# A change to a kernel

A Trainium2 kernel in raw Bass. Each change is traced through the code before it is run; then its result is given, and at the end why.

## The inputs

From the reference program:

~~~python
D_MODEL = 1024
BATCH = 1
SEQ = 256
DEPTH = 1
HEAD_DIM = 64
NSA_HEADS = 8
NSA_KV = 2
SWA_HEADS = 8
SWA_KV = 1
CMP_STRIDE = 16
CMP_LEN = 2 * CMP_STRIDE
CMP_HIDDEN = 256
SEL_LEN = 64
SEL_TOPN = 16
SEL_LOCAL = 2
NSA_WINDOW = 512
SWA_WINDOW = 128
Q_BLOCK = 128
D_FF = 2816
ROPE_THETA = 10000.0
RMS_EPS = 1e-6
FFN_HALF = 0.5
NEG_INF = -1e30
FORCE = 1e9
NSA_Q_W = NSA_HEADS * HEAD_DIM
NSA_KV_W = NSA_KV * HEAD_DIM
NSA_GATE_W = 3 * NSA_HEADS
SWA_Q_W = SWA_HEADS * HEAD_DIM
SWA_KV_W = SWA_KV * HEAD_DIM
IN_WIDTHS = (NSA_Q_W, NSA_KV_W, NSA_KV_W, NSA_KV_W, NSA_KV_W, NSA_KV_W, NSA_KV_W, NSA_GATE_W,
             SWA_Q_W, SWA_KV_W, SWA_KV_W, D_MODEL, D_MODEL)
DEPTH_2 = 2
MLA_HEADS = 8
MLA_NOPE = 64
MLA_ROPE = 32
MLA_V = 64
MLA_Q_RANK = 768
MLA_KV_RANK = 256
DSA_HEADS = 4
DSA_DIM = 64
IDX_HEADS = 8
IDX_DIM = 32
DSA_TOPK_MAX = 256
RET_HEADS = 4
RET_DK = 64
RET_DV = 64
RET_CHUNK = 128
D_FF_2 = 4 * D_MODEL
EPS = 1e-6
SPLITS = MLA_COLS + DSA_COLS + RET_COLS
def setup_inputs(seed=0):
    out = dict(first_inputs(seed))
    for name, value in second_inputs(seed + 1).items():
        if name != "x":
            out[name + "_2"] = value
    return out
def setup_inputs(seed=0):
    import zlib
    import numpy as np
    out = dict(_drawn_inputs(seed))
    spreads = {}
    factors = {'norm_ffn1': 3.27,
     'norm_mix': 4.522,
     'cmp_pe_k': 6.981,
     'swa_sinks': 3.746,
     'norm_ffn2': 3.803,
     'g_q_2': 6.716,
     'g_kv_2': 3.404,
     'g_ret_2': 2.904}
    for name, (base, spread) in spreads.items():
        noise = np.random.default_rng([zlib.crc32(name.encode()), seed]).standard_normal(out[name].shape)
        drawn = base * np.exp(spread * noise) if base else spread * noise
        out[name] = jnp.asarray(drawn.astype(out[name].dtype))
    for name, factor in factors.items():
        out[name] = (out[name] * factor).astype(out[name].dtype)
    return out
~~~

## The kernel

This version passes the check below. Parts that the changes do not touch are left out, as marked.

~~~python
import numpy as np
import concourse.bass as bass
from concourse import mybir
from contextlib import ExitStack
P = 128
T = 256
NT = T // P
D = 1024
KD = D // P
HD = 64
RING = 3
BODY = 6
SPLIT = 3
SLAB = 2048
FF1 = 2816 // T
FF2 = 4096 // T
NCMP = T // 16 - 1
CP = 16
NEG = -1e30
TAKEN = -3e38
MLA_Q = 96
# ... lines 22 to 32 left out
GROW, _at = {}, 0
for _name, _n in GAINS:
# ... lines 35 to 43 stand in the diff
        out[name] = (at, n)
        at += n
# ... lines 46 to 48 left out
C2, NC2 = columns(CONST2)
def constants():
    c1, c2 = np.zeros((P, NC1), np.float32), np.zeros((P, NC2), np.float32)
    def put(name, value):
        where, (at, n) = (c1, C1[name]) if name in C1 else (c2, C2[name])
        where[:value.shape[0], at:at + n] = value
    def perm(half, first=0):
        m = np.zeros((P, P), np.float32)
        for c in range(first, P):
            if (c // half) % 2 == 0:
                m[c + half, c] = -1.0
            else:
                m[c - half, c] = 1.0
        return m
# ... lines 63 to 69 stand in the diff
        return (np.arange(T, dtype=np.float32)[None, :] * inv(half)[rows % half][:, None]).astype(np.float64)
    rows = np.arange(P)
# ... lines 72 to 80 left out
    put("cmp_vis", np.concatenate([s.astype(np.float32) for s in seen], 1))
    put("cos_a", np.cos(angles(32, rows)))
# ... lines 83 to 91 stand in the diff
             for g in gamma]
    put("decay", np.concatenate(decay, 1))
    return c1, c2
def schedule():
# ... lines 96 to 99 left out
    scores, turned, weighted = in_rounds(0, [(a, t) for a in ("slc", "win", "swa") for t in range(NT)])
# ... lines 101 to 113 left out
    for l in (1, 2):
        n = 2 + 2 * l
        S += [("split", n), ("proj", l, "qi"), ("root", n), ("proj", l, "misc"), ("proj", l, "cq0"),
# ... lines 117 to 133 stand in the diff
              ("pv", l, "mla", 1, 1), ("t", l, "mla", 1, 3), ("pv", l, "mla", 1, 2), ("pv", l, "mla", 1, 3), ("o", l, "mla", 1)]
        S += [("mixt", l, 0), ("mixt", l, 1)] + [("wout", l, n) for n in range(4)]
        S += [("split", 3 + 2 * l), ("root", 3 + 2 * l), ("stat", 3 + 2 * l), ("ffn2", l)]
    S += [("norm", 8)]
    return S
HEADS = {"slc": 8, "win": 8, "swa": 8, "dsa": 4, "mla": 8}
# ... lines 140 to 155 stand in the diff
    def outputs(job):
        return [("pv", l) + job] + ([("o", l) + job[:2]] if job[2] == last[job[:2]] else [])
    return ([[("s", l) + job for job in jobs] for jobs in turns], [[("t", l) + job for job in jobs] for jobs in turns],
            [[st for job in jobs for st in outputs(job)] for jobs in turns])
def attention(l, tiles, fill, ahead):
    scores, turned, weighted = in_rounds(l, tiles)
# ... lines 162 to 166 left out
        before = weighted[n - 1] if n else []
# ... lines 168 to 180 left out
def two_blocks(nc, A, const1, const2, out):
    f32, f32r, bf16, i32 = mybir.dt.float32, mybir.dt.float32r, mybir.dt.bfloat16, mybir.dt.int32
    ALU, ACT, AX = mybir.AluOpType, mybir.ActivationFunctionType, mybir.AxisListType
    STEPS = schedule()
    ctx = ExitStack()
    with ctx:
        def sb(name, shape, dt=f32):
            return ctx.enter_context(nc.sbuf_tensor(name, shape, dt))
        def sem(name):
            return ctx.enter_context(nc.semaphore(name))
        raw = sb("raw", [P, RING, SLAB])
# ... lines 192 to 194 left out
        work = sb("work", [P, KD, T])
# ... lines 196 to 200 left out
        ones = sb("ones", [P, P])
# ... lines 202 to 205 left out
        xs = sb("xs", [P, 2, 512])
        xs1 = sb("xs1", [P, 1, T])
        turn_c, turn_s = sb("turn_c", [P, 2, 512]), sb("turn_s", [P, 512])
        probs, probsT = sb("probs", [P, 4, 512]), sb("probsT", [P, 2, 512])
        negm, dsink, esink = sb("negm", [P, 4, 8]), sb("dsink", [P, 2, 8]), sb("esink", [P, 2, 8])
        rsum, coef, rinv8 = sb("rsum", [P, 8, 2, 8]), sb("coef", [P, 8]), sb("rinv8", [P, 8])
        gates = sb("gates", [P, NT, 24])
# ... lines 213 to 218 stand in the diff
        ssq, mean, root, rfin = sb("ssq", [P, 2, NT]), sb("mean", [P, NT]), sb("root", [P, NT]), sb("rfin", [P, NT])
        gkT = sb("gkT", [P, 2, 2, CP])
# ... lines 221 to 223 left out
        scr = sb("scr", [P, 9728])
        def region(at, *shape):
            n = int(np.prod(shape))
            ap = scr[:, at:at + n]
            if len(shape) == 2:
                ap = ap.rearrange("p (a b) -> p a b", a=shape[0])
            if len(shape) == 3:
                ap = ap.rearrange("p (a b c) -> p a b c", a=shape[0], b=shape[1])
            return ap
        sig_gate = region(0, 16, T)
# ... lines 234 to 242 stand in the diff
        vsl, vwn, svt = region(6912, 2, P), region(7168, 2, P), region(7424, 2, HD)
        o_sum = region(7552, 2, NT, 512)
# ... lines 245 to 251 stand in the diff
        krR = region(7312, 1, T)
        mix = region(7568, 2, D)
        by_feature = region(7568, T)
        rvt = sb("rvt", [P, 2, T])
        rgt = sb("rgt", [P, 2, T])
        cmp_h = rgt[0:2 * NCMP, :, :]
        o_tmp = turn_s
        selb = sb("selb", [P, NT, T], bf16)
        score = probsT
        wflat = work[:, :, :].rearrange("p a b -> p (a b)")
        x2 = wflat[:, 0:1024].rearrange("p (v g t) -> p v g t", v=2, g=2)[:, :, :, :]
        xpe = wflat[:, 1024:1024 + 480]
        vblk = wflat[:, 1536:2048]
        gain_tok = wflat[:, 0:D]
        yout = raw[:, 0, :].rearrange("p (t f) -> p t f", t=NT)
        gain_rows = scr[:, 8600:8728]
        cmp_e = turn_c[:, 0, 0:256].rearrange("p (t c) -> p t c", t=2)
        cmp_p = turn_c[:, 1, 0:256].rearrange("p (t c) -> p t c", t=2)
# ... lines 270 to 276 stand in the diff
                at, n = C1[name]
                return cst[0:rows, at:at + n]
            at, n = C2[name]
            return tables[0:rows, at:at + n]
        decay = con("decay").rearrange("p (h b q) -> p h b q", h=4, b=2)
        bank = [ctx.enter_context(nc.psum_tensor(f"bank{i}", [P, 512], f32)) for i in range(8)]
        acc = bank[0:4]
        raw_ready = [sem(f"raw_ready{i}") for i in range(RING)]
# ... lines 285 to 298 left out
        r_ready, tab_ready = sem("r_ready"), sem("tab_ready")
        acc_full = sem("acc_full")
        norm_h, norm_l = sem("norm_h"), sem("norm_l")
        silu_ready, hid_ready, hidh_ready, hidl_ready = sem("silu_ready"), sem("hid_ready"), sem("hidh_ready"), sem("hidl_ready")
        turnc_ready, rope_done = sem("turnc_ready"), sem("rope_done")
        sink_seen, exp_done, pv_done, o_free = sem("sink_seen"), sem("exp_done"), sem("pv_done"), sem("o_free")
        xpe_ready, xpeh_ready, xpel_ready = sem("xpe_ready"), sem("xpeh_ready"), sem("xpel_ready")
        cs_ready, cexp_ready, cp_ready = sem("cs_ready"), sem("cexp_ready"), sem("cp_ready")
        merged, sig_ready = sem("merged"), sem("sig_ready")
# ... lines 308 to 314 stand in the diff
        oc_ready, ot_hi, ot_lo = sem("oc_ready"), sem("ot_hi"), sem("ot_lo")
        half_in, half_hi, half_lo = [sem(f"half_in{i}") for i in range(RING)], sem("half_hi"), sem("half_lo")
        y_weighed = sem("y_weighed")
        y_ready, y_out = [sem(f"y_ready{i}") for i in range(3)], [sem(f"y_out{i}") for i in range(3)]
        slabs, SL = [], {}
        RAWC, _fill = [], [0] * RING
        def slab(key, loads=1):
            s = len(slabs)
            SL[key] = s
            slabs.append(key)
            _fill[s % RING] += 16 * loads
            RAWC.append(_fill[s % RING])
        idle, _small, _turned = [False], [0], [0]
        JOB = {}
        READY = {}
# ... lines 330 to 332 left out
        def job(key, b=None, freed_by=None, of_slab=False):
# ... lines 334 to 350 left out
            if freed_by is None:
                _free[b] += 1
# ... lines 353 to 359 stand in the diff
        hcount = [0]
        HN = {}
        NB, nh = {}, [0]
        RN, TB = {}, {}
# ... lines 364 to 366 left out
        BEFORE = {}
        def bring(key, units, buf):
            BEFORE[key] = BUFUSE.get(buf, [])
            for u in units:
                XSC[u] = (key, buf)
            BUFUSE[buf] = list(units)
        for st in STEPS:
# ... lines 374 to 419 left out
            elif kind == "proj":
# ... lines 421 to 435 left out
                elif name in ("nq0", "nq1", "sq0", "sq1"):
                    bring(st, [(0, name)], {"nq0": 1, "nq1": 0, "sq0": 1, "sq1": 1}[name])
                elif name in ("qi", "aq", "rk", "rq"):
# ... lines 439 to 447 stand in the diff
                    job(st + (n,))
            elif kind == "ukvv":
                for n in range(2, 4):
                    job(("ukv", st[1], n), of_slab=(n == 3))
# ... lines 452 to 459 stand in the diff
                job(st, of_slab=True)
# ... lines 461 to 533 left out
        IDX = [(t, [j, j + 4]) for t in range(NT) for j in range(4)]
        PREV = {st[1]: prev for prev, st in zip(STEPS, STEPS[1:]) if st[0] in ("split", "norm")}
        PREV[1] = ("ffn1", 0)
        def gain(n, k):
            at = NGAIN + k if n == 4 else GROW[NORM_GAIN[n][0]] + NORM_GAIN[n][1] + k
# ... lines 539 to 546 stand in the diff
            if frees:
# ... lines 548 to 553 left out
        def await_bank(eng, key):
            eng.wait_ge(*READY[key])
            return bank[JOB[key][0]]
        def freed(key):
            return bank_free[JOB[key][0]]
        def free_count(key):
            b, frees = JOB[key]
            return bank_free[b], frees + 1
        def rank_gain(l, k):
# ... lines 563 to 569 stand in the diff
        def wl(s):
            return w_lo[:, s % SPLIT, :]
        def halves(ap):
            return ap.rearrange("p (a t) -> p a t", a=2)
# ... lines 574 to 576 left out
            return [(st + (b,), 4 * b, st[2]) for b in range(2)]
# ... lines 578 to 584 stand in the diff
                    "nq0": (src, 2, P, "perm64", c64, nqT[:, 0:2]), "nq1": (src, 2, P, "perm64", c64, nqT[:, 2:4]),
                    "sq0": (src, 2, P, "perm64", c64, sqT[:, 0:2]), "sq1": (src, 2, P, "perm64", c64, sqT[:, 2:4]),
# ... lines 587 to 596 stand in the diff
            tok = slice(t * P, t * P + P)
            if a in ("slc", "win"):
                r = slice(64 * (h // 4), 64 * (h // 4) + 64)
                return nqT[r, h % 4, tok], kT[r, 0 if a == "slc" else 1, :]
            if a == "swa":
                r = slice(64 * (h % 2), 64 * (h % 2) + 64)
                return sqT[r, h // 2, tok], skT[r, 0, :]
# ... lines 604 to 610 stand in the diff
            if a == "swa":
                return svt[:, blk, :]
# ... lines 613 to 615 left out
        def mask_of(a, t):
            if a == "dsa":
                return selb[:, t, 0:P * (t + 1)]
            at = 256 if a == "swa" else 0
            return masks[:, at + 128:at + 256] if t == 0 else masks[:, at:at + 256]
# ... lines 621 to 624 left out
        def load_slab(sp, s):
# ... lines 626 to 648 left out
            elif kind in ("wa", "wb"):
                name = "w_branch_a" if kind == "wa" else "w_branch_b"
                src = A[name][0].rearrange("(k p) (n c) -> n p k c", p=P, c=512)[key[1]]
            elif kind == "wout":
# ... lines 653 to 659 stand in the diff
                for k in range(2):
                    for v in range(2):
                        sp.dma_start(dst[:, k, v], src[k, v]).then_inc(raw_ready[slot], 16)
                return
            k = src.shape[1]
            dst = raw[:, slot, 0:k * src.shape[2]].rearrange("p (k c) -> p k c", k=k)
            sp.dma_start(dst, src).then_inc(raw_ready[slot], 16)
        def width(s):
# ... lines 668 to 674 stand in the diff
            return w.rearrange("(k p) (i c) -> i p k c", p=P, c=256)
        def rows(kind, f):
# ... lines 677 to 680 left out
        def _(sp):
# ... lines 682 to 684 left out
            def load_halves(s):
                src = cols(slabs[s][0], 0)[slabs[s][2]]
                for half, done in enumerate((half_in[s], raw_ready[s])):
                    dst = raw[:, s, 1024 * half:1024 * half + 1024].rearrange("p (k c) -> p k c", k=4)
# ... lines 689 to 756 left out
        def _(pool):
# ... lines 758 to 766 left out
            def scaled(l, name, table, r):
                for dst, src in zip(tab[l][name], table):
                    nc.gpsimd.tensor_tensor(dst, src, r, ALU.mult).then_inc(tab_ready, 1)
            def add_up(a, b):
                return nc.gpsimd.tensor_tensor(sq[:, a, :], sq[:, a, :], sq[:, b, :], ALU.add)
            def stepped_by(ins):
                ins.then_inc(pool_step, 1)
                stepped[0] += 1
                pool.wait_ge(pool_step, stepped[0])
            for st in STEPS:
                if st == ("split", 4):
                    pool.wait_ge(gain_in, 16)
                    pool.wait_ge(norm_h, NB[st] + 8)
                    pool.wait_ge(sq_ready, SQ[4] + 4)
                    for q in range(4):
                        nc.gpsimd.tensor_tensor(quarter(q), quarter(q), gain_tok[:, 512 * (q // 2):512 * (q // 2) + 512], ALU.mult)\
                            .then_inc(gained, 1)
                if st[0] == "stat":
                    n = st[1]
                    if n == 1:
                        pool.wait_ge(r_ready, RN[st] + 1)
                        pool.wait_ge(trig, 2)
                        scaled(0, "64", (cos_p[:, :], sin_p[:, :]), rstd[:, 0, :])
                if st[0] == "tables":
                    _, l, name = st
# ... lines 792 to 798 stand in the diff
                    for name in (("cq0", "cq1"), ("cq2",), ("ckv",))[n]:
                        pool.wait_ge(*free_count(("proj", l, name)))
                    if n == 0:
                        stepped_by(add_up(slice(0, 2), slice(2, 4)))
                    elif n == 1:
                        stepped_by(add_up(slice(0, 2), slice(4, 6)))
# ... lines 805 to 813 stand in the diff
                    pool.wait_ge(*free_count(XSC[st[1:]][0]))
                    pool.wait_ge(tab_ready, table_count(*st[1:]))
                    if r >= 2:
                        pool.wait_ge(rope_done, r - 1)
                    if st[2] == "kc":
                        o = turn_c[:, r % 2, 0:32].rearrange("p (g c) -> p g c", g=2)[:, :, 0:NCMP]
                        i = xs1[:, 0, 0:32].rearrange("p (g c) -> p g c", g=2)[:, :, 0:NCMP]
                        c = cos[:, 31:T:16].unsqueeze(1).to_broadcast([P, 2, NCMP])
                    else:
# ... lines 823 to 836 stand in the diff
            act.dma_start(gain_rows[0:KD, :], A["norm_ffn1"][0].rearrange("(r c) -> r c", c=P)).then_inc(gain0_in, 16)
            act.dma_start(pos_i, A["positions"][0:1, :].to_broadcast([P, T])).then_inc(pos_in, 16)
            nxt = [0]
            def split(s, it=0, free=True):
                act.wait_ge(raw_ready[s % RING], RAWC[s] + 16 * (BODY // RING) * it)
# ... lines 842 to 876 left out
            for st in STEPS:
# ... lines 878 to 998 left out
                elif kind == "proj":
# ... lines 1000 to 1010 left out
                    elif name == "vv":
                        for t in range(NT):
                            for i, dst in enumerate((vsl, vwn)):
                                c = t * T + i * P
                                last = nc.scalar.activation(dst[:, t, :], pb[:, c:c + P], ACT.Copy, scale=rtok[:, 0, t:t + 1])
                        last.then_inc(freed(st), 1)
                    elif name == "misc":
                        for r in range(0, P, 64):
                            nc.scalar.activation(xs[r:r + 64, 0, 0:T], pb[0:64, 0:T], ACT.Copy)
                        for r in range(0, P, 32):
# ... lines 1021 to 1028 stand in the diff
                            last = nc.scalar.activation((rvt if name == "rv" else rgt)[:, t, :], pb[:, t * T:t * T + T],
                                                        ACT.Copy if name == "rv" else ACT.Silu, scale=rtok[:, 0, t:t + 1])
                        last.then_inc(freed(st), 1)
                    elif name in ("cq0", "cq1", "cq2", "ckv"):
                        if name == "ckv":
                            act.wait_ge(r_ready, RN[("stat", 2 + 2 * l)] + 1)
                        k = 2 * ("cq0", "cq1", "cq2", "ckv").index(name)
                        nc.scalar.activation(sq[:, k:k + 2, :], halves(pb[:, :]), ACT.Square)
                        for i in range(2):
                            last = nc.scalar.activation(on_hi[:, k + i, :], pb[:, i * T:i * T + T], ACT.Copy, scale=rank_gain(l, k + i))
                        last.then_inc(ot_hi, 1)
                    else:
                        buf = XSC[(l, "k" if name == "kk" else name)][1]
                        scale = 0.125 if name in ("nq0", "nq1", "sq0", "sq1", "aq", "rk") else 1.0
                        nc.scalar.activation(xs[:, buf, :], pb[:, :], ACT.Copy, scale=scale).then_inc(freed(st), 1)
                        if l == 1 and name == "aq":
                            for t in range(NT):
                                nc.scalar.activation(res[:, t, :], res[:, t, :], ACT.Copy, scale=rfin[:, t:t + 1]).then_inc(h_scaled, 1)
# ... lines 1047 to 1057 stand in the diff
                    act.wait_ge(rank_col, st[1])
                    for t in range(NT):
                        key = ("ukv", st[1], 2 + t)
                        pb = await_bank(act, key)
                        nc.scalar.activation(vm[:, t, :], pb[:, :], ACT.Copy, scale=rcol[:, 0, 1, t:t + 1]).then_inc(freed(key), 1)
# ... lines 1063 to 1150 left out
        def _(dve):
            V = nc.vector
            chain = [0]
            def link(ins):
                ins.then_inc(dve_step, 1)
                chain[0] += 1
                dve.wait_ge(dve_step, chain[0])
# ... lines 1158 to 1226 left out
                V.tensor_copy(identb[:, :], con("ident")).then_inc(setup, 1)
# ... lines 1228 to 1231 left out
                link(V.tensor_scalar(ang, turns, con("inv64"), None, ALU.mult))
# ... lines 1233 to 1254 left out
            for st in STEPS:
# ... lines 1256 to 1308 left out
                        last = V.tensor_scalar(diag[:, t, :], con("ident"), rtok[:, 0, t:t + 1], None, ALU.mult)
# ... lines 1310 to 1378 left out
                elif kind in ("proj", "uq"):
# ... lines 1380 to 1383 left out
                    if kind == "proj" and st[2] == "kcvc":
                        pb = await_bank(dve, st)
                        for v in range(2):
                            for g in range(2):
                                rows_, t0 = slice(64 * g, 64 * g + 64), v * T
                                V.tensor_tensor(x2[0:64, v, g, :], pb[rows_, t0:t0 + T], rstd[rows_, 0, :], ALU.mult)
                                last = V.tensor_tensor(x2[64:128, v, g, 0:T - 1], pb[rows_, t0 + 1:t0 + T], rstd[rows_, 0, 1:T], ALU.mult)
                        last.then_inc(freed(st), 1)
                    if kind == "proj" and st in OT:
# ... lines 1393 to 1395 left out
                        for i in range(2):
                            last = V.scalar_tensor_tensor(on_lo[:, k + i, :], pb[:, i * T:i * T + T], rank_gain(st[1], k + i),
                                                          on_hi[:, k + i, :].bitcast(f32), ALU.mult, ALU.subtract)
                        last.then_inc(freed(st), 1)
                elif kind == "gate":
                    ahead(SL[st])
                    pb = await_bank(dve, st)
                    V.tensor_tensor(sig_gate[:, 2 * st[1]:2 * st[1] + 2, :], halves(pb[:, :]), r2(), ALU.mult).then_inc(freed(st), 1)
                elif kind == "ukv":
# ... lines 1405 to 1415 stand in the diff
                    pb = await_bank(dve, st)
# ... lines 1417 to 1457 left out
                elif kind == "s":
                    _, l, a, t, g = st
                    q, nk = ATT[st[1:]], P * (t + 1)
                    heads = groups(a, t)[g]
                    nh, buf = len(heads), q % 4
# ... lines 1463 to 1465 left out
                    if a == "dsa":
                        dve.wait_ge(retv_done, l)
# ... lines 1468 to 1474 stand in the diff
                        hs = slice(heads[0], heads[-1] + 1, 2)
                        dve.wait_ge(*free_count(st))
                        link(V.tensor_tensor(negm[:, buf, 0:nh], negm[:, buf, 0:nh], nsink[:, hs], ALU.min))
                        V.tensor_tensor(dsink[:, t, hs], negm[:, buf, 0:nh], sink[:, hs], ALU.add).then_inc(sink_seen, 1)
# ... lines 1479 to 1556 left out
                elif kind == "topk":
                    _, l, t, r0, r1 = st
                    nk = P * (t + 1)
# ... lines 1560 to 1563 left out
                    if r1 == TOP_ROUNDS:
                        part = score[:, t, 256:256 + nk]
                        link(V.tensor_scalar(part, sc, 0.75 * TAKEN, NEG, ALU.is_gt, ALU.mult))
                        V.tensor_tensor(selb[:, t, 0:nk], part, con("causal")[:, 256 - nk:256], ALU.add).then_inc(sel_ready, 1)
                elif kind == "rank":
                    pb = await_bank(dve, st)
                    by_token = rtok[:, 0:1, :].to_broadcast([P, 2, NT])
                    link(V.tensor_tensor(rcol[:, 0, :, :], pb[:, 0:2 * NT].rearrange("p (n t) -> p n t", n=2), by_token, ALU.mult))
                    V.tensor_tensor(rcol[:, 0, :, :], rcol[:, 0, :, :], by_token, ALU.mult).then_inc(rank_mean, 1)
# ... lines 1573 to 1585 stand in the diff
                    pb = await_bank(dve, st)
                    if n < 2:
                        V.tensor_tensor(halves(probs[:, n, :]), halves(pb[:, :]), con("decay").rearrange("p (h q) -> p h q", h=4)[:, n::2, :],
                                        ALU.mult).then_inc(freed(st), 1)
                    else:
                        V.tensor_tensor(probs[:, 2, :].rearrange("p (h q) -> p h q", h=4)[:, n - 2::2, :],
                                        pb[:, 0:T].rearrange("p (h q) -> p h q", h=2), decay[:, n - 2::2, 0, :], ALU.mult).then_inc(freed(st), 1)
# ... lines 1593 to 1648 left out
        def _(pe):
# ... lines 1650 to 1677 left out
            def features(out, s, wide, c0, n, K=KD, k0=0, xn=xn):
                return group(out, K, lambda k, lo: w(s, lo)[:, k * wide + c0:k * wide + c0 + n], lambda k, lo: xn(k0 + k, lo))
# ... lines 1680 to 1696 left out
                        mm = nc.tensor.transpose(pb[:, (k % 2) * T + t * P:(k % 2) * T + t * P + P], res[:, t, k * P:k * P + P], con("ident"))
# ... lines 1698 to 1774 left out
            for st in STEPS:
# ... lines 1776 to 1846 left out
                elif kind == "uq":
                    if st[2] == 0:
                        for name in ("cq0", "cq1", "cq2", "ckv"):
                            pe.wait_ge(*free_count(("proj", st[1], name)))
# ... lines 1851 to 1858 stand in the diff
                    weights(s)
# ... lines 1860 to 1871 left out
                elif kind == "rope":
                    src, n, nrow, perm, _, _ = rotation(*st[1:])
# ... lines 1874 to 1916 left out
                elif kind == "s":
                    _, l, a, t, g = st
                    r = next(r for r in rounds(a, t) if g in r)
                    if g != r[0]:
# ... lines 1921 to 1939 stand in the diff
                    q = ATT[st[1:]]
# ... lines 1941 to 1945 left out
                elif kind == "pv":
                    _, l, a, t, g = st
                    heads, n, o = groups(a, t)[g], PVN[st[1:]], ON[st[1:4]][0]
# ... lines 1949 to 1981 left out
                elif kind == "score":
# ... lines 1983 to 1987 left out
                    sides = [(take(pe, key), filled(key)) for key in jobs]
# ... lines 1989 to 2000 left out
                    mm.then_inc(filled(st), 1)
# ... lines 2002 to 2010 stand in the diff
                    if n == 0:
                        pe.wait_ge(rope_done, max(RO[(l, "rk")], RO[(l, "rq")]) + 1)
                    if n % 2:
                        continue
                    blk = n // 2
                    n_q = T - blk * P
                    sides = [(take(pe, ("ret", l, n + i)), filled(("ret", l, n + i))) for i in range(2)]
# ... lines 2018 to 2102 left out
~~~

## The check

Each version is built for the chip and then run in the instruction-level simulator with its race detector on. The run must end, and the outputs must be finite and agree with the reference within bounds. A version can fail by a data race, a semaphore race, a deadlock, NaN or inf, wrong values, a read of memory that it has not written, or a refusal by the build. The simulator fills memory that was never written with NaN and refuses most reads of bytes that still belong to an earlier tile.

## Change 1, to the kernel above

~~~diff
--- before.py
+++ after.py
@@ -35,9 +35,9 @@
     GROW[_name] = _at
     _at += _n
 NGAIN = _at
-CONST1 = [("ident", 128), ("perm64", 128), ("perm32", 128), ("perm96", 128), ("inv64", 1), ("blk", 8),
+CONST1 = [("ident", 128), ("perm64", 128), ("perm32", 128), ("inv64", 1), ("blk", 8),
           ("causal", 256), ("cmp_vis", 256), ("cos_a", 256), ("sin_a", 256), ("band", 256), ("cmp_mask", 256)]
-CONST2 = [("decay", 1024), ("cos_i", 256), ("sin_i", 256), ("cos_m", 256), ("sin_m", 256)]
+CONST2 = [("decay", 1024), ("cos_i", 256), ("sin_i", 256)]
 def columns(table):
     out, at = {}, 0
     for name, n in table:
@@ -63,7 +63,6 @@
     put("ident", np.eye(P, dtype=np.float32))
     put("perm64", perm(32))
     put("perm32", perm(16))
-    put("perm96", perm(16, 64))
     def inv(half):
         return (10000.0 ** (-(np.arange(half, dtype=np.float32) / np.float32(half))).astype(np.float64)).astype(np.float32)
     def angles(half, rows):
@@ -83,9 +82,6 @@
     put("sin_a", np.sin(angles(32, rows)))
     put("cos_i", np.cos(angles(16, rows)))
     put("sin_i", np.sin(angles(16, rows)))
-    turned = (rows >= 64)[:, None]
-    put("cos_m", np.where(turned, np.cos(angles(16, rows)), 1.0))
-    put("sin_m", np.where(turned, np.sin(angles(16, rows)), 0.0))
     gamma = np.log1p(-np.exp2(-5.0 - np.arange(4)))
     rel = q.T - k.T
     decay = [np.concatenate([np.where(rel >= 0, np.exp(np.maximum(rel, 0) * g), 0.0), np.exp((rel + P) * g)], 1)
@@ -117,17 +113,17 @@
               ("stat", n), ("tables", l, "32"), ("tables", l, "64"), ("rope", l, "qi"), ("rope", l, "ak"),
               ("toks", l), ("proj", l, "cq1"), ("rope", l, "ki"), ("proj", l, "cq2"), ("sums", l, 0),
               ("score", l, 0), ("idx", l, 0), ("sums", l, 1), ("idx", l, 1), ("idx", l, 2),
-              ("idx", l, 3), ("proj", l, "ckv"), ("proj", l, "aq"), ("score", l, 1), ("tables", l, "96"),
+              ("idx", l, 3), ("proj", l, "ckv"), ("proj", l, "aq"), ("score", l, 1),
               ("topk", l, 0, 0, 8), ("idx", l, 4), ("idx", l, 5), ("proj", l, "rk"), ("idx", l, 6),
               ("sums", l, 2), ("idx", l, 7), ("proj", l, "rq"), ("rope", l, "aq"), ("rank", l),
               ("rope", l, "rk"), ("proj", l, "rv"), ("rope", l, "rq"), ("rope", l, "kr"), ("rows", l),
               ("uq", l, 0), ("ret", l, 0), ("ret", l, 1), ("ret", l, 2), ("ret", l, 3),
-              ("topk", l, 1, 0, 4), ("topk", l, 1, 4, 8), ("proj", l, "rg"), ("uq", l, 1), ("rope", l, "uq0"),
-              ("retv", l), ("rope", l, "uq1"), ("uq", l, 2), ("uq", l, 3), ("s", l, "dsa", 0, 0),
+              ("topk", l, 1, 0, 4), ("topk", l, 1, 4, 8), ("proj", l, "rg"), ("uq", l, 1),
+              ("retv", l), ("rope", l, "uq"), ("uq", l, 2), ("s", l, "dsa", 0, 0),
               ("s", l, "dsa", 0, 1), ("retn", l), ("s", l, "dsa", 1, 0), ("s", l, "dsa", 1, 1), ("ukv", l),
-              ("t", l, "dsa", 0, 0), ("t", l, "dsa", 0, 1), ("rety", l), ("rope", l, "uq2"), ("ukvv", l),
-              ("rope", l, "uq3"), ("t", l, "dsa", 1, 0), ("pv", l, "dsa", 0, 0), ("pv", l, "dsa", 0, 1), ("o", l, "dsa", 0),
-              ("t", l, "dsa", 1, 1), ("krope", l), ("s", l, "mla", 0, 0), ("s", l, "mla", 0, 1), ("s", l, "mla", 1, 0),
+              ("t", l, "dsa", 0, 0), ("t", l, "dsa", 0, 1), ("rety", l), ("ukvv", l),
+              ("t", l, "dsa", 1, 0), ("pv", l, "dsa", 0, 0), ("pv", l, "dsa", 0, 1), ("o", l, "dsa", 0),
+              ("t", l, "dsa", 1, 1), ("s", l, "mla", 0, 0), ("s", l, "mla", 0, 1), ("s", l, "mla", 1, 0),
               ("s", l, "mla", 1, 1), ("t", l, "mla", 0, 0), ("pv", l, "dsa", 1, 0), ("pv", l, "dsa", 1, 1), ("o", l, "dsa", 1),
               ("t", l, "mla", 0, 1), ("pv", l, "mla", 0, 0), ("t", l, "mla", 1, 0), ("s", l, "mla", 1, 2), ("s", l, "mla", 1, 3),
               ("t", l, "mla", 1, 1), ("pv", l, "mla", 0, 1), ("o", l, "mla", 0), ("pv", l, "mla", 1, 0), ("t", l, "mla", 1, 2),
@@ -140,16 +136,14 @@
 def groups(a, t):
     per = 4 if t == 0 else 2
     order = list(range(HEADS[a]))
-    if a == "mla":
-        return [order[g:g + per] for g in range(0, HEADS[a], per)]
     n = len(order) // 2
-    upper, lower = (order[::2], order[1::2]) if a in ("swa", "dsa") else (order[:n], order[n:])
+    upper, lower = (order[::2], order[1::2]) if a in ("swa", "dsa", "mla") else (order[:n], order[n:])
     return [half[g:g + per] for g in range(0, n, per) for half in (upper, lower)]
 def on_act(st):
     return st[2] == "dsa"
 def rounds(a, t):
     n = len(groups(a, t))
-    return [(g,) for g in range(n)] if a == "mla" else [(g, g + 1) for g in range(0, n, 2)]
+    return [(g, g + 1) for g in range(0, n, 2)]
 def in_rounds(l, tiles):
     turns = [[(a, t, g) for g in r] for a, t in tiles for r in rounds(a, t)]
     last = {(a, t): len(groups(a, t)) - 1 for a, t in tiles}
@@ -213,6 +207,7 @@
         rstd = sb("rstd", [P, 3, T])
         rtok = sb("rtok", [P, 2, NT])
         rcol = sb("rcol", [P, 2, 2, NT])
+        qscale = sb("qscale", [P, NT])
         m8, cneg, gn = sb("m8", [P, 8]), sb("cneg", [P, 2, 8]), sb("gn", [P, 4, 8])
         cmp_w2k, cmp_w2v = sb("cmp_w2k", [P, 2, 2, HD]), sb("cmp_w2v", [P, 2, HD])
         bias1 = sb("bias1", [P, 2])
@@ -234,9 +229,9 @@
         sq = region(0, KD, T)
         unused = region(0, 4, 512)
         diag = region(1536, NT, P)
-        rank_diag = region(256, 2, NT, P)
-        qm = region(0, 8, T)
-        tables = scr[:, 2048:4096]
+        rank_diag = region(256, NT, P)
+        qN, qR = region(0, 4, T), region(1024, 2, T)
+        tables = scr[:, 2048:2048 + NC2]
         band_in = scr[:, 2048:2560]
         nqT, sqT = region(4096, 4, T), region(5120, 4, T)
         kT, skT = region(6144, 2, T), region(6656, 1, T)
@@ -245,7 +240,7 @@
         silu_sb, hid = region(4096, 512), region(4608, 3, 512)
         qiT, kiT = region(4096, 2, T), region(4608, 1, T)
         aqT, akT = region(4864, 2, T), region(5376, 1, T)
-        kfull = region(4096, 8, T)
+        kN = region(4096, 4, T)
         rqT, rkT = region(6144, 2, T), region(6656, 2, T)
         vm = region(6144, 2, 512)
         avt, wit = region(7168, 2, HD), region(7296, 2, 8)
@@ -270,7 +265,7 @@
         pos_i = region(7552, T).bitcast(i32)
         ang, red, turns = region(7808, T), region(8064, T), region(8320, T)
         tab = {0: {"64": (rvt[:, 0, :], rvt[:, 1, :])}}
-        for i, name in enumerate(("64", "32", "96", "q")):
+        for i, name in enumerate(("64", "32")):
             tab.setdefault(1, {})[name] = tab.setdefault(2, {})[name] = (work[:, 2 * i, :], work[:, 2 * i + 1, :])
         def con(name, rows=P):
             if name in C1:
@@ -308,7 +303,7 @@
         dve_step = sem("dve_step")
         act_step = sem("act_step")
         sel_ready, ret_ready, retv_done = sem("sel_ready"), sem("ret_ready"), sem("retv_done")
-        kr_done, idx_done = sem("kr_done"), sem("idx_done")
+        idx_done = sem("idx_done")
         rank_mean, rank_std, rank_col, rank_rows = sem("rank_mean"), sem("rank_std"), sem("rank_col"), sem("rank_rows")
         rows_done = sem("rows_done")
         cmp_done = sem("cmp_done")
@@ -353,7 +348,6 @@
             else:
                 LASTFREE[b] = freed_by
         XSC, RO, BUFUSE = {}, {}, {}
-        LASTROPE = {}
         ATT, PVN, ON = {}, {}, {}
         OO = {}
         _att, _o = [0], [0]
@@ -439,9 +433,10 @@
                     bring(st, [(l, name)], {"qi": 1, "aq": 0, "rk": 1, "rq": 0}[name])
             elif kind == "uq":
                 _, l, n = st
-                slab(st)
+                slab(st, 6)
                 job(st, of_slab=True)
-                bring(st, [(l, f"uq{n}")], (n + 1) % 2)
+                if n == 0:
+                    bring(st, [(l, "uq")], 1)
             elif kind == "ukv":
                 slab(st, 4)
                 for n in range(2):
@@ -452,8 +447,6 @@
             elif kind == "rope":
                 RO[st[1:]] = len(RO)
                 job(st)
-            elif kind == "krope":
-                LASTROPE[st[1]] = len(RO)
             elif kind == "cmp1":
                 slab(st + (0,))
                 slab(st + (1,))
@@ -539,8 +532,8 @@
             return gains[:, at:at + 1]
         FFN = {2: ("g", 1, 0), 5: ("f", 1, 0), 7: ("f", 2, 0)}
         for l in range(3):
-            for i, name in enumerate(("32", "64", "96", "q") if l else ("64",)):
-                TB[(l, name)] = (8 * l - 6 if l else 0) + 2 * i + 2
+            for i, name in enumerate(("32", "64") if l else ("64",)):
+                TB[(l, name)] = (4 * l - 2 if l else 0) + 2 * i + 2
         BYNAME = {"h_ready": h_ready, "norm_l": norm_l, "r_ready": r_ready, "rank_mean": rank_mean}
         def take(pe, key):
             b, frees = JOB[key]
@@ -563,7 +556,7 @@
             g = GROW["g_q_2"] + 6 * (l - 1) + k if k < 6 else GROW["g_kv_2"] + 2 * (l - 1) + k - 6
             return gains[:, g:g + 1]
         def table_count(l, name):
-            table = {"qi": "32", "ki": "32", "kr": "96"}.get(name, "q" if name.startswith("uq") else "64")
+            table = {"qi": "32", "ki": "32", "kr": "32", "uq": "32"}.get(name, "64")
             return TB[(l, table)]
         def wh(s):
             return w_hi[:, s % SPLIT, :]
@@ -578,7 +571,7 @@
         def rotation(l, name):
             buf = XSC[(l, "k" if name == "kk" else name)][1]
             src = xs1 if buf == 2 else xs[:, buf, :].rearrange("p (a t) -> p a t", a=2)
-            c64, c32, c96 = tab[l]["64"], tab[l].get("32"), tab[l].get("96")
+            c64, c32 = tab[l]["64"], tab[l].get("32")
             if name == "kc":
                 c64 = (cos_p[:, :], sin_p[:, :])
             pick = {"sk": (src, 1, P, "perm64", c64, skT), "kc": (src, 1, P, "perm64", c64, kcR), "k": (src, 2, P, "perm64", c64, kT),
@@ -587,10 +580,7 @@
                     "ak": (src[:, 0:1], 1, P, "perm64", c64, akT), "ki": (src[:, 1:2] if buf != 2 else src, 1, P, "perm32", c32, kiT),
                     "qi": (src, 2, P, "perm32", c32, qiT), "aq": (src, 2, P, "perm64", c64, aqT),
                     "rk": (src, 2, P, "perm64", c64, rkT), "rq": (src, 2, P, "perm64", c64, rqT),
-                    "kr": (src, 1, MLA_Q, "perm96", c96, krR)}
-            if name.startswith("uq"):
-                n = int(name[2])
-                return src[0:MLA_Q], 2, MLA_Q, con("perm96")[0:MLA_Q, 0:MLA_Q], [x[0:MLA_Q] for x in tab[l]["q"]], qm[0:MLA_Q, 2 * n:2 * n + 2]
+                    "kr": (src, 1, P, "perm32", c32, krR), "uq": (src, 2, P, "perm32", (con("cos_i"), con("sin_i")), qR)}
             a, n, rows, perm, tabs, dst = pick[name]
             return a[0:rows], n, rows, con(perm)[0:rows, 0:rows], (tabs[0][0:rows], tabs[1][0:rows]), dst[0:rows]
         def operands(l, a, t, h):
@@ -604,7 +594,12 @@
             if a == "dsa":
                 r = slice(64 * (h % 2), 64 * (h % 2) + 64)
                 return aqT[r, h // 2, tok], akT[r, 0, :]
-            return qm[0:MLA_Q, h, tok], kfull[0:MLA_Q, h, :]
+            r = slice(64 * (h % 2), 64 * (h % 2) + 64)
+            return qN[r, h // 2, tok], kN[r, h // 2, :]
+        def turned_operands(l, t, h):
+            m = h // 4
+            r = slice(32 * (h % 4), 32 * (h % 4) + 32)
+            return qR[r, m, t * P:t * P + P], krR[r, 0, :]
         def values(a, h, blk):
             if a in ("slc", "win"):
                 return (vsl if a == "slc" else vwn)[:, blk, 64 * (h // 4):64 * (h // 4) + 64]
@@ -653,7 +648,15 @@
                 w = A["w_out"][0] if key[1] == 0 else A["w_out_2"][key[1] - 1]
                 src = w.rearrange("(b k p) (n c) -> b n p k c", p=P, b=2, c=512)[key[2] % 2, key[2] // 2]
             elif kind == "uq":
-                src = A["w_uq_2"][key[1] - 1].rearrange("(k p) c -> p k c", p=P)[:, :, 192 * key[2]:192 * key[2] + 192]
+                src = A["w_uq_2"][key[1] - 1].rearrange("(k p) (h c) -> k p h c", p=P, c=MLA_Q)
+                dst = raw[:, slot, 0:6 * 256].rearrange("p (k c) -> p k c", k=6)
+                for k in range(6):
+                    if key[2] == 0:
+                        sp.dma_start(dst[:, k, :].rearrange("p (h c) -> p h c", c=32), src[k, :, :, HD:MLA_Q]).then_inc(raw_ready[slot], 16)
+                    else:
+                        heads = slice(4 * key[2] - 4, 4 * key[2])
+                        sp.dma_start(dst[:, k, :].rearrange("p (h c) -> p h c", c=HD), src[k, :, heads, 0:HD]).then_inc(raw_ready[slot], 16)
+                return
             else:
                 src = A["w_ukv_2"][key[1] - 1].rearrange("(k p) (h v c) -> k v p h c", p=P, h=8, v=2)
                 dst = raw[:, slot, :].rearrange("p (k v h c) -> p k v h c", k=2, v=2, h=8)
@@ -668,7 +671,7 @@
             key = slabs[s]
             if key[0] == "proj":
                 return KD * sum(n for _, n in pieces(key[1], key[2]))
-            return 6 * 192 if key[0] == "uq" else SLAB
+            return 6 * 256 if key[0] == "uq" else SLAB
         def cols(kind, f):
             w = {"g": lambda: A[f"ffn{f + 1}_gate"][0], "u": lambda: A[f"ffn{f + 1}_up"][0],
                  "f": lambda: A["w_ff1_2"][f - 1]}[kind]()
@@ -792,7 +795,7 @@
                     if name == "32":
                         pool.wait_ge(r_ready, RN[("stat", 2 + 2 * l)] + 1)
                         pool.wait_ge(tables_in, 16)
-                    c = {"32": "i", "64": "a", "96": "m"}[name]
+                    c = {"32": "i", "64": "a"}[name]
                     scaled(l, name, (con("cos_" + c), con("sin_" + c)), rstd[:, 0, :])
                 if st[0] == "sums":
                     _, l, n = st
@@ -805,9 +808,6 @@
                         add_up(0, 1).then_inc(sq_sum, 1)
                     else:
                         add_up(6, 7).then_inc(sq_sum, 1)
-                if st[0] == "rows":
-                    pool.wait_ge(r_ready, RN[st] + 1)
-                    scaled(st[1], "q", (con("cos_m"), con("sin_m")), rstd[:, 1, :])
                 if st[0] == "rope":
                     r = RO[st[1:]]
                     src, n, nrow, _, (cos, _), dst = rotation(*st[1:])
@@ -823,14 +823,6 @@
                         o = turn_c[0:nrow, r % 2, 0:n * T].rearrange("p (a t) -> p a t", a=n)
                         i, c = src, cos.unsqueeze(1).to_broadcast([nrow, n, T])
                     nc.gpsimd.tensor_tensor(o, i, c, ALU.mult).then_inc(turnc_ready, 1)
-                if st[0] == "krope":
-                    l = st[1]
-                    pool.wait_ge(rope_done, RO[(l, "kr")] + 1)
-                    pool.wait_ge(turnc_ready, LASTROPE[l])
-                    for g in range(len(groups("dsa", 1))):
-                        pool.wait_ge(*READY[("s", l, "dsa", 1, g)])
-                    nc.gpsimd.tensor_copy(kfull[64:96, :, :], krR[64:96, 0, :].unsqueeze(1).to_broadcast([32, 8, T])).then_inc(kr_done, 1)
-                    pool.wait_ge(kr_done, l)
         @block.scalar
         def _(act):
             act.dma_start(cst[:, 0:P], const1[:, 0:P]).then_inc(ident_in, 16)
@@ -1021,8 +1013,8 @@
                             nc.scalar.activation(xs[r:r + 32, 0, T:2 * T], pb[64:96, 0:T], ACT.Copy)
                         for r in BEFORE[st + ("b",)]:
                             act.wait_ge(rope_done, RO[r] + 1)
-                        nc.scalar.activation(xs1[0:64, 0, :], pb[0:64, 0:T], ACT.Copy)
-                        nc.scalar.activation(xs1[64:96, 0, :], pb[96:128, 0:T], ACT.Copy)
+                        for r in range(0, P, 32):
+                            nc.scalar.activation(xs1[r:r + 32, 0, :], pb[96:128, 0:T], ACT.Copy)
                         nc.scalar.activation(by_feature[0:72, :], pb[0:72, T:2 * T], ACT.Copy).then_inc(freed(st), 1)
                     elif name in ("rv", "rg"):
                         for t in range(NT):
@@ -1047,11 +1039,11 @@
                 elif kind == "uq":
                     _, l, n = st
                     ahead(SL[st])
-                    for r in BEFORE[st]:
+                    for r in BEFORE.get(st, []):
                         act.wait_ge(rope_done, RO[r] + 1)
                     pb = await_bank(act, st)
-                    buf = XSC[(l, f"uq{n}")][1]
-                    nc.scalar.activation(xs[0:MLA_Q, buf, :], pb[0:MLA_Q, :], ACT.Copy, scale=MLA_Q ** -0.5).then_inc(freed(st), 1)
+                    to = qN[:, 2 * n - 2:2 * n, :] if n else halves(xs[:, XSC[(l, "uq")][1], :])
+                    nc.scalar.activation(to, halves(pb[:, :]), ACT.Copy).then_inc(freed(st), 1)
                 elif kind == "ukv":
                     ahead(SL[st])
                 elif kind == "ukvv":
@@ -1405,11 +1397,8 @@
                     ahead(SL[st], 1)
                     for n in range(2):
                         pb = await_bank(dve, st + (n,))
-                        for i in range(2):
-                            r = slice(64 * i, 64 * i + 64)
-                            last = V.tensor_tensor(kfull[0:64, 4 * n + i:4 * n + 4:2, :], halves(pb[r, :]),
-                                                   rstd[r, 2:3, :].to_broadcast([64, 2, T]), ALU.mult)
-                        last.then_inc(freed(st + (n,)), 1)
+                        V.tensor_tensor(kN[:, 2 * n:2 * n + 2, :], halves(pb[:, :]), rstd[:, 2:3, :].to_broadcast([P, 2, T]), ALU.mult)\
+                            .then_inc(freed(st + (n,)), 1)
                 elif kind == "rope":
                     r = RO[st[1:]]
                     _, n, nrow, _, (_, sin), dst = rotation(*st[1:])
@@ -1468,7 +1457,8 @@
                         dve.wait_ge(sel_ready, 2 * (l - 1) + t + 1)
                     for i in range(nh):
                         c = slice(i * nk, i * nk + nk)
-                        ins = V.tensor_tensor_reduce(out=probs[:, buf, c], in0=pb[:, c], in1=mask_of(a, t), scale=-1.0, scalar=3e38,
+                        ins = V.tensor_tensor_reduce(out=probs[:, buf, c], in0=pb[:, c], in1=mask_of(a, t),
+                                                     scale=qscale[:, t:t + 1] if a == "mla" else -1.0, scalar=3e38,
                                                      op0=ALU.add, op1=ALU.min, accum_out=negm[:, buf, i:i + 1])
                     ins.then_inc(freed(st), 1)
                     if a == "swa":
@@ -1573,13 +1563,13 @@
                     dve.wait_ge(rank_std, st[1])
                     link(V.reciprocal(rcol[:, 1, :, :], rcol[:, 1, :, :]))
                     link(V.tensor_tensor(rcol[:, 0, :, :], rcol[:, 1, :, :], by_token, ALU.mult))
-                    for n in range(2):
-                        for t in range(NT):
-                            last = V.tensor_scalar(rank_diag[:, n, t, :], con("ident"), rcol[:, 0, n, t:t + 1], None, ALU.mult)
+                    link(V.tensor_scalar(qscale[:, :], rcol[:, 0, 0, :], -MLA_Q ** -0.5, None, ALU.mult))
+                    for t in range(NT):
+                        last = V.tensor_scalar(rank_diag[:, t, :], con("ident"), rcol[:, 0, 1, t:t + 1], None, ALU.mult)
                     last.then_inc(rank_col, 1)
                 elif kind == "rows":
                     pb = await_bank(dve, st)
-                    V.tensor_copy(rstd[:, 1:3, :], halves(pb[:, :])).then_inc(r_ready, 1)
+                    V.tensor_copy(rstd[:, 2, :], pb[:, 0:T]).then_inc(r_ready, 1)
                     dve.wait_ge(r_ready, RN[st] + 1)
                 elif kind == "ret":
                     _, l, n = st
@@ -1851,8 +1841,8 @@
                     s = SL[st]
                     weights(s)
                     pb = take(pe, st)
-                    for i in range(2):
-                        mm = features(pb[0:MLA_Q, i * T:i * T + T], s, 192, i * MLA_Q, MLA_Q, K=6, xn=on)
+                    for m in range(2):
+                        mm = features(pb[:, m * T:m * T + T], s, 256, m * P, P, K=6, xn=on)
                     mm.then_inc(filled(st), 1)
                 elif kind == "ukv":
                     s = SL[st]
@@ -1921,19 +1911,24 @@
                         continue
                     nk = P * (t + 1)
                     if g == 0:
-                        need = {"slc": ("k", "nq1"), "win": ("k", "nq1"), "swa": ("sk", "sq1"), "dsa": ("ak", "aq"), "mla": ("uq0",)}[a]
+                        need = {"slc": ("k", "nq1"), "win": ("k", "nq1"), "swa": ("sk", "sq1"), "dsa": ("ak", "aq"), "mla": ("uq", "kr")}[a]
                         pe.wait_ge(rope_done, max(RO[(l, u)] for u in need) + 1)
                         if a == "mla":
-                            pe.wait_ge(kr_done, l)
+                            for n in (1, 2):
+                                pe.wait_ge(*free_count(("uq", l, n)))
                             pe.wait_ge(*free_count(("ukv", l, 1)))
-                    if a == "mla":
-                        pe.wait_ge(rope_done, RO[(l, f"uq{groups(a, t)[g][-1] // 2}")] + 1)
                     sides = [(take(pe, ("s", l, a, t, g_)), groups(a, t)[g_], filled(("s", l, a, t, g_))) for g_ in r]
                     n = len(sides[0][1])
                     for i in range(n):
                         for pb, heads, full in sides:
                             q_, k_ = operands(l, a, t, heads[i])
-                            mm = MM(pb[:, i * nk:i * nk + nk], q_, k_[:, 0:nk], start=True, stop=True, skip_group_check=True)
+                            mm = MM(pb[:, i * nk:i * nk + nk], q_, k_[:, 0:nk], start=(a != "mla" or i == 0), stop=(a != "mla"), skip_group_check=True)
+                            if i == n - 1 and a != "mla":
+                                mm.then_inc(full, 1)
+                    for i in range(n if a == "mla" else 0):
+                        for pb, heads, full in sides:
+                            q_, k_ = turned_operands(l, t, heads[i])
+                            mm = MM(pb[:, i * nk:i * nk + nk], q_, k_[:, 0:nk], start=False, stop=True, skip_group_check=True)
                             if i == n - 1:
                                 mm.then_inc(full, 1)
                 elif kind == "t":
@@ -2002,9 +1997,8 @@
                 elif kind == "rows":
                     pe.wait_ge(rank_col, st[1])
                     pb = take(pe, st)
-                    for n in range(2):
-                        for t in range(NT):
-                            mm = MM(pb[:, n * T + t * P:n * T + t * P + P], ones[:, :], rank_diag[:, n, t, :], start=True, stop=True)
+                    for t in range(NT):
+                        mm = MM(pb[:, t * P:t * P + P], ones[:, :], rank_diag[:, t, :], start=True, stop=True)
                     mm.then_inc(filled(st), 1)
                 elif kind == "ret":
                     _, l, n = st
~~~

### Trace

1. The diff, in order.
 - Constants: `perm96`, `cos_m`, `sin_m` go; `NC2` falls from 2048 to 1536.
 - Schedule: table "96", two of four `uq` ropes, `("uq", l, 3)` and `krope` go.
 - `groups`/`rounds`: mla now splits by head parity and runs in pairs.
 - Buffers: new `qscale`, `qN`, `qR`, `kN`; `rank_diag` halves; `tables` shrinks.
 - `kr_done`, `LASTROPE` go; `slab(st, 6)`; `TB` renumbered; `table_count` and `rotation` gain "uq" and "32" for "kr".
 - Operands: nope part from `qN`/`kN`, turned part from `qR`/`krR`.
 - Loads: six DMAs per `uq` slab. Pool loses `rows` and `krope`.
 - ACT: `xs1` filled in four 32-row blocks; `uq` writes `xs` or `qN`.
 - DVE: `kN` in one write, `scale=qscale`, one diagonal, `rstd[:, 2, :]`.
 - PE: `uq` M=128, two accumulating passes in the mla scores, half of `rows`.

2. Slab counts. `slab(st, 6)` adds 96 to the slot's fill. `load_slab` runs k = 0..5 and each trip issues one DMA with `.then_inc(raw_ready[slot], 16)`: 96. Trip 0 of n=0 moves [128, 8, 32], 256 columns; n=1 and n=2 move [128, 4, 64], also 256. `width` is 6*256 = 1536, under `SLAB` 2048. The counts agree.

3. Do the columns land on the heads read? n=0: head h at 32h, so m=0 holds heads 0..3 at rows 32*(h%4), as `turned_operands` reads. n=1: heads 0,1 in m=0 and 2,3 in m=1, to `qN[:, 0:2]`; n=2 to `qN[:, 2:4]`. `qN[r, h // 2]` with rows 64*(h%2) matches. `kN[:, 2*n:2*n+2]`, half a, row half i is head 4n+2a+i, the same head that the removed slice `4*n+i:4*n+4:2` named.

4. Overlaps in `scr`. `qN` is 0..1024, `qR` 1024..1536, `rank_diag` 256..512, `kN` 4096..5120, `aqT` 4864..5376. Does ACT's `qN` write meet PE's read of `rank_diag`? ACT awaits the bank of `("uq", l, 1)`, filled after `rows` on PE, and the Trainium skill states that MATMULs complete in program order. Does `kN` overwrite a live `aqT`? DVE evacuated every dsa score bank earlier in its own order. Both close.

5. Table counts. Layer 0 gives 2. `4 * l - 2 + 2 * i + 2` gives 4 and 6 for l=1, 8 and 10 for l=2, two Pool increments per table, "32" first as scheduled. "uq" waits for "32" though it reads `con("cos_i")`; Pool waited `tables_in` before "32", so the constants are present. `decay` in the same region is read in both layers, so `tables` is meant to persist.

6. `xs` buffers. `bring(st, [(l, "uq")], 1)` follows rk in buffer 1; `BEFORE` makes ACT wait for rk's rope. n=1,2 use `BEFORE.get(st, [])` and write `qN`. PE waits `free_count` of both before mla, and `rope_done` for "uq" and "kr". The first readers are covered.

7. Is the scale kept? `qscale` is rcol[:,0,0]·(−96^-0.5); the sign replaces −1.0, and the query's normalisation comes in per token there instead of in the removed "q" table. The mask term becomes about +1e29 times a positive factor, still never the minimum. `qscale` follows linked writes. It is a [P,1] fp32 SBUF operand; the builder's signature for `scale` is not printed, which leaves a small doubt.

8. `kr`: four copies of `pb[96:128]` at rows 0, 32, 64, 96, turned by `perm32` in 32-row blocks, all 128 rows written. `krR` 7312..7568 stays clear of `wit`, which ends at 7312.

9. Written bits. In a bank, i=0 has `start=True`; later heads have `start=False`. By the Trainium skill's page "PSUM — Partial Sum Buffer", the first clears the bank's bits in the quadrants written, M is 128 so all four, the later heads overwrite their own columns, and the turned pass adds. At t=0 four heads by 128 columns is 512, one bank. Arithmetically sound.

10. Which row tiles write each bank? Round (0,1) at t=1: upper heads 0,2, lower heads 1,3. Nope pass: upper bank takes rows 0..63 for both heads, lower bank rows 64..127; one row tile per bank. Turned pass, with `r = slice(32 * (h % 4), ...)`: upper bank takes head 0 from rows 0..31, then head 2 from rows 64..95; lower bank takes head 1 from rows 32..63, then head 3 from rows 96..127. At t=0 the upper bank alternates rows 0, 64, 0, 64. So each bank receives matmuls from different row tiles, all 128 output partitions, so the same quadrants.

11. Does anything separate those writes? Between head 0 and head 2 in the upper bank stands one matmul of head 1 into the other bank, and no wait. Already at the start of the turned pass, head 1 (rows 32..63) enters the lower bank behind head 3's nope matmul (rows 64..127). The same PSUM page warns that different row tiles cannot access one bank at the same time, that software must synchronise them, and that two such writes into one bank × quadrant raise the collision error. The TensorE page says that matmuls in distinct row groups run concurrently, starts about 4 ns apart. FIFO completion does not keep them from overlapping.

12. Does the rest of the kernel keep off this? slc and win split at h//4, matching rows 64*(h//4); swa and dsa split by parity, matching 64*(h%2); `IDX` pairs `[j, j + 4]`, the two heads that share 32-row block j. Every printed grouping puts one row tile in one bank. The old mla used rows 0..95 for every head. The turned pass is the first to break the pattern.

13. Remaining places. `rows` writes and copies only 256 columns, `rstd[:, 2]`; printed readers use index 2. Pairing in `s` takes two adjacent jobs' banks, both free of later work, so no cycle shows. The pv and o lines for mla with parity heads are left out. Space shrinks in `cst` and grows by 8 bytes.

14. Forecast. Counts, tables, heads and ordering across engines close. What stands is two row tiles writing one PSUM bank and quadrant in every mla round with no wait between them: a bank conflict on the chip. Whether the race detector sees a conflict inside one engine's queue is uncertain, so passing remains quite possible. The lesser doubt is the pointer `scale`. The expected first failure is the PSUM conflict.

Verdict before the run: it fails with a data race (chance of passing: 45 in 100).

### Result

The version failed with a data race.

~~~text
PsumBankConflict: PSUM bank conflict (core 0): PE WRITE(bank7) and the earlier PE WRITE(bank7) both use PSUM bank 7, partitions 0-31, and nothing orders them: the earlier instruction is PE instruction #4888 and engine PE is only synchronized with PE instructions through #4855. PSUM collision: two Tensor Engine matmuls from different row tiles (stationary operands at SBUF partitions 0 and 64, tiling mode 32x128) write the same PSUM bank quadrant (partitions 0-127 and 0-127) without ordering. The PE array runs different row tiles of one tiling mode concurrently; on trn2 this is NRT error 1004 (PSUM_COLLISION) at 4 or more fp32 columns per matmul and silently wrong sums at 1-2 columns.
Prior Instruction I-7845 :  PE Matmult out=[dt.float32@bank7_set:[[512, 128], [1, 128]]] in=[dt.float32@scr_set+7312:[[9728, 32], [1, 128]], dt.float32@scr_set+1024:[[9728, 32], [1, 128]]] start_tensor_calc=False stop_tensor_calc=True tile_size=(32, 128) tile_position=(0, 0) 
Current Instruction I-7847 :  PE Matmult out=[dt.float32@bank7_set+128:[[512, 128], [1, 128]]] in=[dt.float32@scr_set+629904:[[9728, 32], [1, 128]], dt.float32@scr_set+623616:[[9728, 32], [1, 128]]] start_tensor_calc=False stop_tensor_calc=True tile_size=(32, 128) tile_position=(64, 0) 
~~~

## Trying a fix

Steps 10 and 11 found it. PE I-7845 multiplies from tile_position (0, 0), I-7847 from (64, 0): heads 32 * (h % 4) apart, both in bank7, tiling mode 32x128. Each mla round needs PE to wait for its previous turned heads before the next pair enters the same banks.

~~~diff
--- before.py
+++ after.py
@@ -305,4 +305,5 @@
         sel_ready, ret_ready, retv_done = sem("sel_ready"), sem("ret_ready"), sem("retv_done")
         idx_done = sem("idx_done")
+        row_step, row_steps = sem("row_step"), [0]
         rank_mean, rank_std, rank_col, rank_rows = sem("rank_mean"), sem("rank_std"), sem("rank_col"), sem("rank_rows")
         rows_done = sem("rows_done")
@@ -1927,9 +1928,12 @@
                                 mm.then_inc(full, 1)
                     for i in range(n if a == "mla" else 0):
+                        if i:
+                            pe.wait_ge(row_step, row_steps[0])
                         for pb, heads, full in sides:
                             q_, k_ = turned_operands(l, t, heads[i])
                             mm = MM(pb[:, i * nk:i * nk + nk], q_, k_[:, 0:nk], start=False, stop=True, skip_group_check=True)
-                            if i == n - 1:
-                                mm.then_inc(full, 1)
+                            mm.then_inc(full if i == n - 1 else row_step, 1)
+                            if i < n - 1:
+                                row_steps[0] += 1
                 elif kind == "t":
                     q = ATT[st[1:]]
~~~

Each pair of turned matmuls adds two to row_step, and PE waits for both before it changes row tile in either bank; the last pair still signals full. PE never waits for work behind the wait, so no deadlock arises. The switch from 64-row to 32-row tiles stays unwaited: I-7846 made it in the other bank unflagged. The left-out exp and output lines for parity-split mla heads may hide a second fault, but passing is likelier. Chance of passing: 77 in 100.

The patched version passed the check.

The run confirms that the `row_step` waits clear the reported conflict and that the run ends; it was not run on a chip. Only the pairs before the last add to `row_step`; the last pair of a round signals `full` alone. The waits cure the fault and give up the overlap of successive turned pairs. Giving each bank one row tile through the layout of `qR` would also mend it; with the 32-row slices kept, at t=0 a bank takes four heads, while `qR` holds two heads per 32-row block, so `qR` would have to be wider or the heads grouped otherwise. "I-7846 made it in the other bank unflagged" is inferred: no message prints that instruction, and the 64-row to 32-row switch stays without a wait.

## Why change 1 failed

The deciding rule is in the message and on the Trainium skill's page "PSUM — Partial Sum Buffer": two row tiles of one tiling mode must not write one bank × quadrant without ordering, and program order on PE does not supply it. That page measured error 1004 at 4 or more fp32 columns; here each matmul writes 128 columns, so a run on a chip could meet that error. Before the change `qm[0:MLA_Q, h, tok]` and `kfull[0:MLA_Q, h, :]` started every mla head at row 0.

The trace in hindsight. The forecast was right, and steps 10 and 11 decided it. Step 1 is false where it says "two of four `uq` ropes": all four go and one `("rope", l, "uq")` is added. Step 11's further example, head 1 behind head 3's nope matmul, is not the reported pair: it crosses from 64-row to 32-row tiles, while the rule speaks of one tiling mode. Step 12's claim that `[j, j + 4]` share a row block rests on left-out operand lines. The result settles step 14's doubt: the detector does see a conflict inside PE's queue. The patched version keeps `scale=qscale` and passes, which settles step 7's doubt, and it passes with the pv and o lines that step 13 could not see.

To carry over. When a change regroups which heads share a PSUM bank or narrows a matmul's row slice, list the start partition and the row count of the operands for every matmul into that bank; different row tiles of one tiling mode that write the same quadrant need an ordering that program order on PE does not give.
